# A change to a kernel

A Trainium2 kernel in raw Bass for eight cores. Each change is traced through the code before it is run; then its result is given, and at the end why.

## The inputs

From the reference program:

~~~python
D_MODEL = 1024
BATCH = 16
SEQ = 2048
DEPTH = 1
CHUNK = 64
Q_BLOCK = 128
MIX_WIDTH = D_MODEL
LRU_WIDTH = MIX_WIDTH // 2
LRU_BLOCKS = 8
LRU_BLOCK_DIM = LRU_WIDTH // LRU_BLOCKS
LRU_CONV = 4
LRU_C = 8.0
DIFF_WIDTH = MIX_WIDTH - LRU_WIDTH
DIFF_HEADS = 4
DIFF_VDIM = DIFF_WIDTH // DIFF_HEADS
DIFF_QK = DIFF_VDIM // 2
REL_BUCKETS = 32
REL_MAX_DIST = 128
FFN_MULT = 3
D_FF = FFN_MULT * D_MODEL
FFN_CONV = 3
EPS = 1e-6
SUBLN_EPS = 1e-5
NEG_INF = -1e30
IN_COLS = 2 * LRU_WIDTH + 2 * DIFF_WIDTH + DIFF_WIDTH
kernel_name = "hymba_rglru_diffattn_convffn"
def setup_inputs(seed: int = 0) -> dict:
    key = jax.random.key(seed)
    ks = jax.random.split(key, 24)
    f32 = jnp.float32
    nrm = lambda k, shape, sc: jax.random.normal(k, shape, f32) * sc
    a_c = jax.random.uniform(ks[8], (DEPTH, LRU_WIDTH), f32, 0.9, 0.999)
    a = a_c ** (1.0 / LRU_C)
    lru_lambda = jnp.log(a) - jnp.log1p(-a)
    return {
        "x": nrm(ks[0], (BATCH, SEQ, D_MODEL), 1.0),
        "norm1_g": 1.0 + nrm(ks[1], (DEPTH, D_MODEL), 0.02),
        "w_in": nrm(ks[2], (DEPTH, D_MODEL, IN_COLS), D_MODEL ** -0.5),
        "lru_conv_w": nrm(ks[3], (DEPTH, LRU_CONV, LRU_WIDTH), LRU_CONV ** -0.5),
        "lru_conv_b": nrm(ks[4], (DEPTH, LRU_WIDTH), 0.01),
        "lru_wa": nrm(ks[5], (DEPTH, LRU_BLOCKS, LRU_BLOCK_DIM, LRU_BLOCK_DIM), LRU_BLOCK_DIM ** -0.5),
        "lru_ba": nrm(ks[6], (DEPTH, LRU_BLOCKS, LRU_BLOCK_DIM), 0.01),
        "lru_wx": nrm(ks[7], (DEPTH, LRU_BLOCKS, LRU_BLOCK_DIM, LRU_BLOCK_DIM), LRU_BLOCK_DIM ** -0.5),
        "lru_bx": nrm(ks[9], (DEPTH, LRU_BLOCKS, LRU_BLOCK_DIM), 0.01),
        "lru_lambda": lru_lambda,
        "diff_lq1": nrm(ks[10], (DEPTH, DIFF_QK), 0.1),
        "diff_lk1": nrm(ks[11], (DEPTH, DIFF_QK), 0.1),
        "diff_lq2": nrm(ks[12], (DEPTH, DIFF_QK), 0.1),
        "diff_lk2": nrm(ks[13], (DEPTH, DIFF_QK), 0.1),
        "diff_subln_g": 1.0 + nrm(ks[14], (DEPTH, DIFF_VDIM), 0.02),
        "rel_bias": nrm(ks[15], (REL_BUCKETS, DIFF_HEADS), 0.5),
        "w_out": nrm(ks[16], (DEPTH, MIX_WIDTH, D_MODEL), MIX_WIDTH ** -0.5),
        "norm2_g": 1.0 + nrm(ks[17], (DEPTH, D_MODEL), 0.02),
        "ffn_w_up": nrm(ks[18], (DEPTH, D_MODEL, 2 * D_FF), D_MODEL ** -0.5),
        "ffn_conv_w": nrm(ks[19], (DEPTH, FFN_CONV, D_FF), FFN_CONV ** -0.5),
        "ffn_conv_b": nrm(ks[20], (DEPTH, D_FF), 0.01),
        "ffn_w_down": nrm(ks[21], (DEPTH, D_FF, D_MODEL), D_FF ** -0.5),
        "final_norm_g": 1.0 + nrm(ks[22], (D_MODEL,), 0.02),
    }
~~~

## The kernel

This version passes the check below. Parts that the changes do not touch are left out, as marked.

~~~python
import math
from contextlib import ExitStack
import numpy as np
import concourse.bass as bass
import concourse.mybir as mybir
from concourse.bass_utils import run_bass_kernel_spmd
F32 = mybir.dt.float32
BF16 = mybir.dt.bfloat16
AF = mybir.ActivationFunctionType
ALU = mybir.AluOpType
AX = mybir.AxisListType
NCORES = 8
D = 1024
G = 512
LAMBDA_INIT = 0.8 - 0.6 * math.exp(-0.3 * 0)
EPS = 1e-6
SUBLN_EPS = 1e-5
NRING = 3
KVS = 4
SLACK = 2.0
TW = 516
class Buf:
    __slots__ = ("name", "w", "r")
    def __init__(self, name):
        self.name = name
        self.w = None
        self.r = {}
class Sched:
    NDS = 52
    def __init__(self, nc, stack):
        self.nc = nc
        self.eng = {"pe": nc.tensor, "act": nc.scalar, "dve": nc.vector, "pool": nc.gpsimd, "sp": nc.sync}
        self.prog = {k: [] for k in self.eng}
        self.sems = {}
        for k in ["pe", "act", "dve", "pool"]:
            self.sems[("e", k)] = stack.enter_context(nc.semaphore("s_" + k))
        for i in range(self.NDS):
            self.sems[("d", i)] = stack.enter_context(nc.semaphore("d%d" % i))
        self.ecount = {k: 0 for k in self.eng}
        self.dcount = [0] * self.NDS
        self.dpool = {"sp": list(range(0, 24)), "pool": list(range(24, 52))}
        self.dnext = {"sp": 0, "pool": 0}
        self.waited = {k: {} for k in self.eng}
        self.free_at = {k: 0.0 for k in self.eng}
        self.done_at = {}
        self.wire = {"sp": 0.0, "pool": 0.0}
        self.func_set = None
    def _need(self, eng, reads, writes):
        need = {}
        def add(s, v):
            if need.get(s, 0) < v:
                need[s] = v
        for b in reads:
            if b.w is not None:
                add(*b.w)
        for b in writes:
            if b.w is not None:
                add(*b.w)
            for s, v in b.r.items():
                add(s, v)
        if eng == "pe":
            need.pop(("e", "pe"), None)
        return need
    def _deps(self, eng, need):
        out = []
        for s, v in need.items():
            if self.waited[eng].get(s, 0) >= v:
                continue
            self.waited[eng][s] = v
            out.append((s, v))
        return out
    def _update(self, reads, writes, tok):
        s, v = tok
        for b in reads:
            if b.r.get(s, 0) < v:
                b.r[s] = v
        for b in writes:
            b.w = tok
            b.r = {}
    def start_of(self, eng, reads, writes):
        t = self.free_at[eng]
        for s, v in self._need(eng, reads, writes).items():
            d = self.done_at[(s, v)] + (0.06 if s == ("e", eng) else 0.15)
            if d > t:
                t = d
        return t
    def op(self, eng, fn, reads=(), writes=(), dur=0.5, gap=0.0):
        t = self.start_of(eng, reads, writes)
        waits = self._deps(eng, self._need(eng, reads, writes))
        self.ecount[eng] += 1
        tok = (("e", eng), self.ecount[eng])
        self.prog[eng].append((fn, waits, tok[0], 1))
        self._update(reads, writes, tok)
        self.free_at[eng] = t + dur
        self.done_at[tok] = t + dur + gap
        return tok
    def dma(self, q, out, in_, reads=(), writes=(), nbytes=0, rate=None, **kw):
        rate = rate or (300e3 if q == "sp" else 220e3)
        t = self.start_of(q, reads, writes)
        waits = self._deps(q, self._need(q, reads, writes))
        pool_ = self.dpool[q]
        i = pool_[self.dnext[q] % len(pool_)]
        self.dnext[q] += 1
        s = ("d", i)
        prev = self.dcount[i]
        if prev and self.waited[q].get(s, 0) < prev:
            self.waited[q][s] = prev
            waits.append((s, prev))
            t = max(t, self.done_at[(s, prev)])
        self.dcount[i] += 16
        tok = (s, self.dcount[i])
        self.prog[q].append((lambda e: e.dma_start(out=out, in_=in_, **kw), waits, s, 16))
        self._update(reads, writes, tok)
        self.free_at[q] = t + 0.1
        o = "pool" if q == "sp" else "sp"
        t0 = max(self.wire[q], t)
        dt = nbytes / rate
        share = min(dt, max(0.0, self.wire[o] - t0))
        self.wire[q] = t0 + dt + share
        self.done_at[tok] = self.wire[q] + 4.0
        return tok
    def wait_all(self, eng, toks):
        waits = []
        for s, v in toks:
            if self.waited[eng].get(s, 0) < v:
                self.waited[eng][s] = v
                waits.append((s, v))
        self.prog[eng].append((None, waits, None, 0))
    def emit(self, block):
        def mk(k):
            def body(e):
                for fn, waits, sem, inc in self.prog[k]:
                    for s, v in waits:
                        e.wait_ge(self.sems[s], v)
                    if fn is not None:
                        ins = fn(e)
                        ins.then_inc(self.sems[sem], inc)
            return body
        block.tensor(mk("pe"))
        block.scalar(mk("act"))
        block.vector(mk("dve"))
        block.gpsimd(mk("pool"))
        block.sync(mk("sp"))
class Chain:
    __slots__ = ("gen", "prio", "seq", "req")
    def __init__(self, gen, prio, seq):
        self.gen = gen
        self.prio = prio
        self.seq = seq
        self.req = next(gen, None)
class Flow:
    def __init__(self, sched, pools):
        self.s = sched
        self.pools = {k: list(range(n)) for k, n in pools.items()}
        self.marks = set()
        self.live = []
        self.n = 0
        self.mode = "exp"
    def go(self, gen, prio):
        self.n += 1
        c = Chain(gen, prio, self.n)
        if c.req is not None:
            self.live.append(c)
            self.live.sort(key=lambda c: (c.prio, c.seq))
    def _step(self, c, value=None):
        try:
            c.req = c.gen.send(value)
        except StopIteration:
            c.req = None
            self.live.remove(c)
    def _settle(self):
        moved = True
        while moved:
            moved = False
            for c in list(self.live):
                while c.req is not None and c.req[0] not in ("op", "dma"):
                    k = c.req[0]
                    if k == "get":
                        free = self.pools[c.req[1]]
                        if not free:
                            break
                        self._step(c, free.pop(0))
                    elif k == "put":
                        self.pools[c.req[1]].append(c.req[2])
                        self._step(c)
                    elif k == "need":
                        if c.req[1] not in self.marks:
                            break
                        self._step(c)
                    elif k == "mark":
                        self.marks.add(c.req[1])
                        self._step(c)
                    elif k == "go":
                        g, p = c.req[1], c.req[2]
                        self._step(c)
                        self.go(g, p)
                    elif k == "mode":
                        self.mode = c.req[1]
                        self._step(c)
                    moved = True
    def run(self):
        s = self.s
        while self.live:
            self._settle()
            best = None
            for c in self.live:
                r = c.req
                if r[0] == "op":
                    if r[6] is not None and r[6] != self.mode:
                        continue
                    t = s.start_of(r[1], r[4], r[5])
                elif r[0] == "dma":
                    t = s.start_of(r[1], r[4], r[5])
                else:
                    continue
                key = (round(t, 3), c.prio, c.seq)
                if best is None or key < best[0]:
                    best = (key, c)
            if best is None:
                if self.live:
                    raise RuntimeError("stuck: " + " ".join("%s:%s" % (c.req[0], c.req[1]) for c in self.live))
                break
            c = best[1]
            r = c.req
            if r[0] == "op":
                dur = r[2]
                if r[6] is not None and r[6] != s.func_set:
                    s.func_set = r[6]
                    dur += 1.3
                tok = s.op(r[1], r[3], r[4], r[5], dur, r[7])
            else:
                tok = s.dma(r[1], r[2], r[3], r[4], r[5], r[6], **(r[7] if len(r) > 7 else {}))
            self._step(c, tok)
def t_pe(cols, n=1):
    return n * (cols / 2400.0 + 0.0025)
def t_act(cols):
    return 0.19 + cols / 1200.0
def t_dve(cols, rate=1):
    return 0.16 + cols / (880.0 * (1.6 if rate == 2 else 1.0))
def t_pool(cols, two=True):
    return 0.18 + cols * (0.0021 if two else 0.001)
def o_pe(dur, fn, reads, writes):
    return ("op", "pe", dur, fn, reads, writes, None, 0.15)
def o_act(cols, fn, reads, writes, tset=None):
    return ("op", "act", t_act(cols), fn, reads, writes, tset, 0.1)
def o_dve(cols, fn, reads, writes, rate=1):
    return ("op", "dve", t_dve(cols, rate), fn, reads, writes, None, 0.08)
def o_pool(cols, fn, reads, writes, two=True, dur=None):
    return ("op", "pool", t_pool(cols, two) if dur is None else dur, fn, reads, writes, None, 0.05)
class Pack:
    def __init__(self):
        self.cols = []
        self.off = {}
        self.n = 0
    def add(self, name, arr):
        arr = np.ascontiguousarray(arr, dtype=np.float32).reshape(128, -1)
        self.off[name] = (self.n, arr.shape[1])
        self.cols.append(arr)
        self.n += arr.shape[1]
    def build(self):
        return np.ascontiguousarray(np.concatenate(self.cols, axis=1))
def _rel_bucket_np(rel):
    half = 16
    max_exact = 8
    ret = (rel > 0).astype(np.int32) * half
    n = np.abs(rel)
    nf = np.maximum(n, 1).astype(np.float32)
    large = max_exact + (np.log(nf / max_exact) / math.log(128 / max_exact) * (half - max_exact)).astype(np.int32)
    large = np.minimum(large, half - 1)
    return ret + np.where(n < max_exact, n, large)
def _chunkT(v, nchunk):
    return np.asarray(v, np.float32).reshape(nchunk, 128).T
# ... lines 273 to 314 left out
def slab_of(w):
    k = w.shape[0] // 128
    return w.reshape(k, 128, w.shape[1]).transpose(1, 0, 2).reshape(128, -1)
def build(nseq, S, pk_off, npar, st_off, nst):
    NG = S // G
    ngrp = nseq * NG
    NPRE = min(3, ngrp)
    PRE = [("k", 0), ("q", 0), ("v", 0), ("lrux", 0), ("k", 1), ("v", 1), ("gate", 0), ("k", 2), ("v", 2), ("q", 1)]
    nc = bass.Bass("TRN2", target_bir_lowering=False)
    x_d = nc.dram_tensor("x", [ngrp, 128, 8, G], F32, kind="ExternalInput").ap()
    wa_d = nc.dram_tensor("wa", [19, 128, 4096], F32, kind="ExternalInput").ap()
    wd_d = nc.dram_tensor("wd", [8, 128, 3072], F32, kind="ExternalInput").ap()
    par_d = nc.dram_tensor("params", [128, npar], F32, kind="ExternalInput").ap()
    stg_d = nc.dram_tensor("stage", [128, nst], F32, kind="ExternalInput").ap()
    out_d = nc.dram_tensor("out", [ngrp, 128, 8, G], F32, kind="ExternalOutput").ap()
    sa_d = nc.dram_tensor("wa16", [19, 128, 4096], BF16).ap()
    sh_d = nc.dram_tensor("h16", [128, 8 * G], BF16).ap()
    sd_d = nc.dram_tensor("wd16", [8, 128, 3072], BF16).ap()
    with ExitStack() as st:
        S_ = Sched(nc, st)
        T = lambda name, shape, dt: st.enter_context(nc.sbuf_tensor(name, shape, dt))
        NPOOL = {"G": 6, "N": 6, "L": 9, "O": 1}
        prm = T("prm", [128, npar], F32)
        ring = T("ring", [128, NRING, 4096], BF16)
        KT = T("KT", [128, KVS, 4, G], BF16)
        Va = T("Va", [128, KVS * 4, 4, 130], BF16)
        xp = T("xp", [128, 8, 2, G], F32)
        H = T("H", [128, 2, 8, G], BF16)
# ... lines 343 to 347 left out
        PT = T("PT", [128, 3, G], BF16)
        ob = T("ob", [128, 4, 128], BF16)
        bdw = T("bdw", [128, 2, 4, 128], BF16)
        ident = T("ident", [128, 128], BF16)
        ones = T("ones", [128, 128], F32)
        tG = T("tG", [128, NPOOL["G"], TW], F32)
        tN = T("tN", [128, NPOOL["N"], G], F32)
# ... lines 355 to 360 left out
        banks = [st.enter_context(nc.psum_tensor("pb%d" % i, [128, 512], F32)) for i in range(8)]
        block = st.enter_context(nc.Block())
        def pv(name, a=0, b=None):
            o, n = pk_off[name]
            return prm[:, o + a:o + (n if b is None else b)]
        stg = tG[:].rearrange("p a b -> p (a b)")
        def sv(name):
            o, n = st_off[name]
            return stg[:, o:o + n]
        SM = {}
        smn = [0]
        def smalloc(name, n):
            SM[name] = (smn[0], n)
            smn[0] += n
        def smv(name, a=0, b=None):
            o, n = SM[name]
            return sm[:, o + a:o + (n if b is None else b)]
        for name, n in [("lam", 1), ("neglam", 1), ("e1", 1), ("e2", 1), ("s1", 1), ("s2", 1), ("cneg", 4),
                        ("hba", 4), ("hbx", 4), ("cneg2", 4), ("lnhalf", 1), ("dummy", 1), ("subg2", 1), ("half", 1), ("eps", 1), ("seps", 1),
# ... lines 380 to 399 left out
        b_ob = Buf("ob")
        b_bdw, b_ident, b_ones = Buf("bdw"), Buf("ident"), Buf("ones")
        b_G, b_N, b_L, b_O = (nb(k, NPOOL[k]) for k in "GNLO")
        b_sm = {k: Buf("sm_" + k) for k in SM}
        b_lhalo = nb("lhalo", 4)
        b_lstate = nb("lstate", 4)
        b_fhalo = nb("fhalo", 24)
        b_ps = nb("ps", 8)
        b_out = Buf("out")
        DB = (5, 6, 7)
        SB = (0, 1)
        AC = 2
        out_toks = []
        op = S_.op
        SL_IN, SL_OUT, SL_UP = 0, 5, 7
        b_stage = b_G
# ... lines 416 to 420 left out
        nsmall = pk_off["biasT"][0]
        op("pool", lambda e: e.memset(ones[:], 1.0), writes=[b_ones])
        op("pool", lambda e: e.memset(smv("eps"), EPS), writes=[b_sm["eps"]])
        op("pool", lambda e: e.memset(smv("seps"), SUBLN_EPS), writes=[b_sm["seps"]])
# ... lines 425 to 428 left out
        op("act", lambda e: e.activation(out=smv("dummy"), in_=smv("half"), func=AF.Ln), [b_sm["half"]],
           [b_sm["dummy"]], 1.5)
        S_.func_set = "exp"
        t1 = tO[:, 0, 0:128]
        def setup():
            yield need(("pre_dma",))
            yield o_dve(128, lambda e: e.tensor_copy(out=ident[:], in_=sv("ident")), b_stage, [b_ident])
            for k, nm in enumerate(("lru_wa", "lru_wx")):
                yield o_dve(512, lambda e, k=k, nm=nm: e.tensor_copy(
                    out=bdw[:, k, :, :], in_=sv(nm).rearrange("p (c m) -> p c m", c=4)), b_stage, [b_bdw])
            for k, (a, b) in enumerate((("diff_lq1", "diff_lk1"), ("diff_lq2", "diff_lk2"))):
                s_n, e_n = "s%d" % (k + 1), "e%d" % (k + 1)
                yield o_dve(64, lambda e, a=a, b=b: e.tensor_tensor(out=t1[:, 0:64], in0=sv(a), in1=sv(b),
                                                                    op=ALU.mult), b_stage, [b_O[0]])
                yield o_dve(64, lambda e, s_n=s_n: e.tensor_reduce(out=smv(s_n), in_=t1[:, 0:64], axis=AX.X,
                                                                   op=ALU.add), [b_O[0]], [b_sm[s_n]])
                yield o_act(1, lambda e, s_n=s_n, e_n=e_n: e.activation(out=smv(e_n), in_=smv(s_n), func=AF.Exp),
                            [b_sm[s_n]], [b_sm[e_n]], "exp")
            yield o_dve(1, lambda e: e.tensor_tensor(out=smv("lam"), in0=smv("e1"), in1=smv("e2"), op=ALU.subtract),
                        [b_sm["e1"], b_sm["e2"]], [b_sm["lam"]])
            yield o_dve(1, lambda e: e.tensor_scalar(out=smv("neglam"), in0=smv("lam"), scalar1=-1.0,
                                                     scalar2=-LAMBDA_INIT, op0=ALU.mult, op1=ALU.add),
                        [b_sm["lam"]], [b_sm["neglam"]])
            yield o_act(4, lambda e: e.activation(out=smv("tmp4"), in_=pv("llam"), func=AF.Exp, scale=-1.0),
                        [b_prm], [b_sm["tmp4"]], "exp")
            yield o_act(4, lambda e: e.activation(out=smv("tmp4"), in_=smv("tmp4"), func=AF.Ln, bias=1.0, scale=1.0),
                        [b_sm["tmp4"]], [b_sm["tmp4"]], "exp")
            for dst, src, sb, k in (("cneg2", smv("tmp4"), b_sm["tmp4"], -4.0),
                                    ("cneg", smv("tmp4"), b_sm["tmp4"], -8.0),
                                    ("hba", pv("lba"), b_prm, 0.5), ("hbx", pv("lbx"), b_prm, 0.5),
                                    ("subg2", pv("subg"), b_prm, 1.0 - LAMBDA_INIT), ("farn", pv("farb"), b_prm, -1.0)):
                yield o_dve(4, lambda e, dst=dst, src=src, k=k: e.tensor_scalar(out=smv(dst), in0=src, scalar1=k,
                                                                                scalar2=None, op0=ALU.mult),
                            [sb], [b_sm[dst]])
            for h in range(4):
                yield o_act(256, lambda e, h=h: e.activation(out=pv("biasT", h * 256, h * 256 + 256),
                                                             in_=pv("biasT", h * 256, h * 256 + 256),
                                                             func=AF.Identity, bias=smv("farn", h, h + 1), scale=1.0),
                            [b_sm["farn"], b_bias], [b_bias])
            yield mark(("setup",))
        def go(gen, prio):
            return ("go", gen, prio)
        P_T, P_SMALL, P_EV, P_D, P_BG = 0, 1, 2, 3, 5
        def sooner(*ops, slack=0.0):
            end = lambda k: S_.start_of(ops[k][1], ops[k][4], ops[k][5]) + ops[k][2] - (slack if k == len(ops) - 1 else 0)
            return ops[min(range(len(ops)), key=end)]
        def copy_op(out, in_, reads, writes, cols=G, scale=1.0):
            a_ = o_act(cols, lambda e: e.activation(out=out, in_=in_, func=AF.Copy, scale=scale), reads, writes)
            if scale == 1.0:
                d_ = o_dve(cols, lambda e: e.tensor_copy(out=out, in_=in_), reads, writes)
            else:
                d_ = o_dve(cols, lambda e: e.tensor_scalar(out=out, in0=in_, scalar1=scale, scalar2=None, op0=ALU.mult),
                           reads, writes)
            return sooner(a_, d_)
        def first_of(g):
            return g % NG == 0
        def rstd_tail(acc):
            bk = yield get("bank")
            bank = DB[bk]
            yield o_pe(t_pe(4 * G), lambda e: e.matmul(banks[bank][:], lhsT=ones[:], rhs=tN[:, acc, :], start=True,
                                                       stop=True),
                       [b_ones, b_N[acc]], [b_ps[bank]])
            yield put("N", acc)
            return (yield from rstd_of(bk))
        def rstd_of(bk):
            bank = DB[bk]
            rb = yield get("N")
            yield o_act(G, lambda e: e.activation(out=tN[:, rb, :], in_=banks[bank][:], func=AF.Ln, scale=1.0 / D,
                                                  bias=smv("eps")),
                        [b_ps[bank], b_sm["eps"]], [b_N[rb]], "exp")
            yield put("bank", bk)
            yield o_act(G, lambda e: e.activation(out=tN[:, rb, :], in_=tN[:, rb, :], func=AF.Exp, scale=-0.5),
                        [b_N[rb]], [b_N[rb]], "exp")
            return rb
        def square_add(src, b_src, key, i, st_, on_act, add_dve=False):
            sq = yield get("N")
            a_ = o_act(G, lambda e: e.activation(out=tN[:, sq, :], in_=src, func=AF.Square), [b_src], [b_N[sq]])
            p_ = o_pool(G, lambda e: e.tensor_tensor(out=tN[:, sq, :], in0=src, in1=src, op=ALU.mult), [b_src], [b_N[sq]])
            yield a_ if on_act else sooner(a_, p_, slack=SLACK)
            if i:
                yield need((key, "sq", i - 1))
            if i == 0:
                st_["acc"] = sq
            else:
                acc = st_["acc"]
                fn = lambda e: e.tensor_tensor(out=tN[:, acc, :], in0=tN[:, acc, :], in1=tN[:, sq, :], op=ALU.add)
                d_, p_ = (o_(G, fn, [b_N[acc], b_N[sq]], [b_N[acc]]) for o_ in (o_dve, o_pool))
                yield d_ if add_dve else sooner(d_, p_, slack=SLACK)
                yield put("N", sq)
            yield mark((key, "sq", i))
        def scale_chunks(src_of, gname, hd, rb, key):
            for d in range(8):
                src, b_src = src_of(d)
                yield o_dve(G, lambda e, d=d, src=src: e.scalar_tensor_tensor(
                    out=hd[0][:, d, :], in0=src, scalar=pv(gname, d, d + 1), in1=tN[:, rb, :], op0=ALU.mult,
                    op1=ALU.mult), [b_src, b_N[rb], b_prm], [hd[1][d]])
            yield put("N", rb)
            yield mark(key)
        def x_src(tag, g, d):
            sl = xslots[(tag, g)]
            if len(sl) == 8:
                return tL[:, sl[d], 0:G], b_L[sl[d]]
            return xp[:, sl[d // 2], d % 2, :], b_x[sl[d // 2]][d % 2]
        def x_load(tag, g):
            sl = []
            for i in range(4):
                s_ = yield get("x")
                sl.append(s_)
                yield ("dma", "sp", xp[:, s_, :, :], x_d[g, :, 2 * i:2 * i + 2, :], [], b_x[s_], 512 << 10)
            xslots[(tag, g)] = sl
            yield mark((tag, g))
        def stage_load(i, half):
            sb = yield get("st")
            yield ("dma", "sp", xp[:, 4 + 2 * sb:6 + 2 * sb, :, :].rearrange("p a b c -> p (a b c)"),
                   wa_d[i, :, half * 2048:half * 2048 + 2048], [], b_x[4 + 2 * sb] + b_x[5 + 2 * sb], 1 << 20)
            staged[(i, half)] = sb
            yield mark(("st", i, half))
        staged = {}
        def stage_load_l(i):
            sl = []
            for d in range(8):
                sl.append((yield get("L")))
            assert sl == list(range(sl[0], sl[0] + 8))
            for half in range(2):
                a_ = sl[4 * half]
                yield ("dma", "sp", tL[:, a_:a_ + 4, 0:G],
                       wa_d[i, :, half * 2048:half * 2048 + 2048].rearrange("p (a b) -> p a b", a=4), [],
                       b_L[a_:a_ + 4], 1 << 20)
                staged[(i, half)] = sl[4 * half:4 * half + 4]
                yield mark(("st", i, half))
        def x_chain():
            for g in range(1, NPRE):
                yield from x_load("n1", g)
                if g > 1:
                    yield ("go", keep_h(g), P_D)
            yield from x_loader()
        def keep_h(g):
            yield need(("h1e", g))
            yield ("dma", "sp", sh_d, HT[g][0].rearrange("p a b -> p (a b)"), HT[g][1], [b_sh], 1 << 20)
            for kd in ("lrux", "gate", "q"):
                yield need(("u", kd, g - 1, 3))
            yield ("dma", "sp", HT[1][0].rearrange("p a b -> p (a b)"), sh_d, [b_sh], HT[1][1], 1 << 20)
            yield mark(("h1", g))
        def opening():
# ... lines 573 to 584 left out
            for n, (kind, i) in enumerate(slabs):
                if n in fresh and n > 2:
                    for half in range(2):
                        yield from stage_load(i, half)
# ... lines 589 to 594 left out
        def store_slab(m, i):
            yield need(("slab", m))
            r = pre_ring[i]
            yield ("dma", "sp", sa_d[i], rv(r)[:, 0:4096], b_rv(r), [b_sa[i]], 1 << 20)
            yield mark(("stored", i))
        def x_loader():
            for g in range(ngrp):
                if g > 0:
                    yield need(("load_res", g))
                yield from x_load("res", g)
                if NPRE <= g + 2 < ngrp:
                    yield from x_load("n1", g + 2)
        HT = [(H[:, 0], b_H[0]), (H[:, 1], b_H[1]), (aT[:, 0:8, :], b_aT[0:8]), (aT[:, 8:16, :], b_aT[8:16])]
        def h_of(g, early):
            return HT[g] if early or g == 0 else HT[1]
        def norm1(g, tag, early):
            hd = h_of(g, early)
            yield need((tag, g))
            st_ = {}
            key = (tag + "s", g)
            for d in range(8):
                src, b_src = x_src(tag, g, d)
                yield from square_add(src, b_src, key, d, st_, early, g < 2)
            rb = yield from rstd_tail(st_["acc"])
            if not early:
                for kd in ("lrux", "gate", "q"):
                    yield need(("u", kd, g - 1, 3))
# ... lines 622 to 627 left out
        def rv(r):
            return ring[:, r, :] if r < NRING else aT[:, 16:24, :].rearrange("p a b -> p (a b)")
        def b_rv(r):
            return [b_ring[r]] if r < NRING else b_aT[16:24]
        def mm8(bank, r, c, hd):
            def f(e):
                for kk in range(8):
                    last = e.matmul(banks[bank][:], lhsT=rv(r)[:, kk * 512 + c * 128:kk * 512 + (c + 1) * 128],
                                    rhs=hd[0][:, kk, :], start=(kk == 0), stop=(kk == 7))
                return last
            return o_pe(t_pe(G, 8), f, b_rv(r) + hd[1], [b_ps[bank]])
        def mmv(bank, r, t, hd):
            def f(e):
                for kk in range(8):
                    last = e.matmul(banks[bank][:], lhsT=hd[0][:, kk, t * 128:(t + 1) * 128],
                                    rhs=rv(r)[:, kk * 512:(kk + 1) * 512], start=(kk == 0), stop=(kk == 7))
                return last
            return o_pe(t_pe(G, 8), f, b_rv(r) + hd[1], [b_ps[bank]])
        def mmo(bank, r, c):
            def f(e):
                for kk in range(8):
                    last = e.matmul(banks[bank][:], lhsT=rv(r)[:, kk * 512 + c * 128:kk * 512 + (c + 1) * 128],
                                    rhs=mixT[:, kk, :], start=(kk == 0), stop=(kk == 7))
                return last
            return o_pe(t_pe(G, 8), f, b_rv(r) + b_mix, [b_ps[bank]])
        def mmd(bank, r, part):
            def f(e):
                for kk in range(8 * part, 8 * part + 8):
                    last = e.matmul(banks[bank][:], lhsT=rv(r)[:, kk * 128:(kk + 1) * 128], rhs=aT[:, kk, :],
                                    start=(kk == 0), stop=(kk == 23))
                return last
            return o_pe(t_pe(G, 8), f, b_rv(r) + b_aT[8 * part:8 * part + 8], [b_ps[bank]])
        def fin_q(g, h, bk):
            bank = DB[bk]
            if g > 0:
                yield need(("tq", g - 1, h))
            for c in range(2):
                lo, hi = c * 64, c * 64 + 64
                yield copy_op(qz[lo:hi, h, c, :], banks[bank][lo:hi, :], [b_ps[bank]], [b_q[h]], G, 0.125)
            yield put("bank", bk)
            yield mark(("q", g, h))
        def fin_k(g, h, bk):
            bank = DB[bk]
            if g >= KVS:
                yield need(("tq", g - 1, h))
            yield copy_op(KT[:, g % KVS, h, :], banks[bank][:], [b_ps[bank]], [b_K[g % KVS][h]])
            yield put("bank", bk)
            yield mark(("k", g, h))
        def fin_v(g, t, bk):
            bank = DB[bk]
            if g >= KVS:
                yield need(("tpv", g - 1, 3))
            yield copy_op(Va[:, (g % KVS) * 4 + t, :, 0:128], banks[bank][:].rearrange("p (h e) -> p h e", h=4),
                          [b_ps[bank]], [b_V[g % KVS][t]])
            yield put("bank", bk)
            yield mark(("v", g, t))
        def fin_gate(g, c, bk):
            bank = DB[bk]
            if g > 0:
                yield need(("lru", g - 1, c))
            yield o_act(G, lambda e: e.activation(out=gg[:, c, :], in_=banks[bank][:], func=AF.Gelu_apprx_tanh),
                        [b_ps[bank]], [b_gg[c]], "gelu")
            yield put("bank", bk)
            yield mark(("gg", g, c))
        def back_to_exp():
            return o_act(1, lambda e: e.activation(out=smv("dummy"), in_=smv("half"), func=AF.Ln), [b_sm["half"]],
                         [b_sm["dummy"]], "exp")
        def gate_alone(g):
            yield need(("u", "gate", g, 0))
            if g > 0:
                yield need(("lru", g - 1, 3))
            yield ("mode", "gelu")
            for c in range(4):
                yield need(("gg", g, c))
                yield need(("tanh", g, c))
            yield ("mode", "exp")
            yield back_to_exp()
# ... lines 705 to 749 left out
        def lru(g, c, xc):
# ... lines 751 to 762 left out
            for which, hb in ((0, "hba"), (1, "hbx")):
# ... lines 764 to 769 left out
                yield o_pe(t_pe(G), lambda e, which=which, bank=bank: e.matmul(
                    banks[bank][:], lhsT=bdw[:, which, c, :], rhs=xcb[:, lk, :], start=True, stop=True),
                           [b_bdw, b_xcb[lk]], [b_ps[bank]])
                yield o_act(G, lambda e, bank=bank, t_=t_, hb=hb: e.activation(
                    out=tL[:, t_, 0:G], in_=banks[bank][:], func=AF.Tanh, scale=0.5, bias=smv(hb, c, c + 1)),
                            [b_ps[bank], b_sm[hb]], [b_L[t_]], "gelu")
                yield put("bank", bk)
            yield put("lru", lk)
# ... lines 778 to 788 left out
            def a(dst, src, func, extra, **kw):
                return o_act(G, lambda e: e.activation(out=tL[:, dst, 0:G], in_=tL[:, src, 0:G], func=func, **kw),
                             [b_L[src]] + extra, [b_L[dst]], "exp")
# ... lines 792 to 814 left out
        def fin_upg(f, fc, bk):
            bank = DB[bk]
            gb = yield get("G")
            if first_of(f):
                yield o_dve(2, lambda e: e.memset(tG[:, gb, 0:2], 0.0), [], [b_G[gb]])
            else:
                yield o_pool(2, lambda e: e.tensor_copy(out=tG[:, gb, 0:2], in_=fhalo[:, fc, :]), [b_fhalo[fc]],
                             [b_G[gb]], dur=0.45)
            yield o_act(G, lambda e: e.activation(out=tG[:, gb, 2:514], in_=banks[bank][:], func=AF.Copy),
                        [b_ps[bank]], [b_G[gb]])
            w = lambda j: pv("fcw", fc * 3 + j, fc * 3 + j + 1)
            ga = yield get("G")
            yield o_act(G, lambda e: e.activation(out=tG[:, ga, 0:G], in_=banks[bank][:], func=AF.Identity, scale=w(2),
                                                  bias=pv("fcb", fc, fc + 1)), [b_ps[bank], b_prm], [b_G[ga]])
            yield put("bank", bk)
            yield o_pool(2, lambda e: e.tensor_copy(out=fhalo[:, fc, :], in_=tG[:, gb, 512:514]), [b_G[gb]],
# ... lines 831 to 839 left out
        def fin_val(f, fc, bk):
            bank = DB[bk]
            yield need(("gelu", f, fc // 4))
            yield o_dve(G, lambda e: e.tensor_tensor(out=aT[:, fc, :], in0=banks[bank][:], in1=aT[:, fc, :],
                                                     op=ALU.mult), [b_ps[bank], b_aT[fc]], [b_aT[fc]])
            yield put("bank", bk)
            yield mark(("val", f, fc))
        res_state = {}
        def fin_res(kind, f, d, bk):
            bank = DB[bk]
            yield need(("res", f))
            s_, k = xslots[("res", f)][d // 2], d % 2
            xs = xp[:, s_, k, :]
            yield o_dve(G, lambda e: e.tensor_tensor(out=xs, in0=banks[bank][:], in1=xs, op=ALU.add),
                        [b_ps[bank], b_x[s_][k]], [b_x[s_][k]])
            yield put("bank", bk)
            st_ = res_state.setdefault((kind, f), {})
            yield from square_add(xs, b_x[s_][k], (kind, f), d, st_, True, kind == "down" and f == ngrp - 1)
            if d < 7:
                return
# ... lines 860 to 870 left out
            for i in range(4):
# ... lines 872 to 877 left out
                tk = yield ("dma", "sp", out_d[f, :, 2 * i:2 * i + 2, :], xp[:, sl[i], :, :], b_x[sl[i]], [b_out],
                            512 << 10)
                out_toks.append(tk)
                yield put("x", sl[i])
            yield put("N", rb)
        def attention(g, pace):
# ... lines 884 to 892 left out
            for n, (h, j, c) in enumerate(tiles):
                if pace is not None:
                    yield need(("d", pace(n / len(tiles))))
                s_ = yield get("S")
                bank = SB[s_]
                i0 = max(0, j - qt * 4)
                N = (4 - i0) * 128
                slot = (base + j // 4) % KVS
                jj = j % 4
                yield o_pe(t_pe(N), lambda e, bank=bank, N=N, slot=slot, h=h, jj=jj, c=c, i0=i0: e.matmul(
                    banks[bank][:, 0:N], lhsT=KT[:, slot, h, jj * 128:(jj + 1) * 128], rhs=qz[:, h, c, i0 * 128:G],
                    start=True, stop=True), [b_K[slot][h], b_q[h]], [b_ps[bank]])
                if j == nj - 1 and c == 1:
                    yield mark(("tq", g, h))
                yield go(tile(g, n, h, j, c, s_, i0, N, slot, nj, n == len(tiles) - 1), P_T)
        def tile(g, n, h, j, c, s_, i0, N, slot, nj, last_tile):
# ... lines 909 to 917 left out
            if wn:
                bias_ap = pv("biasT", h * 256 + boff, h * 256 + boff + wn)
                yield o_dve(wn, lambda e: e.tensor_tensor(out=banks[bank][:, 0:wn], in0=banks[bank][:, 0:wn],
                                                          in1=bias_ap, op=ALU.add), [b_ps[bank], b_bias], [b_ps[bank]])
            p = yield get("PT")
            yield o_act(N, lambda e: e.activation(out=PT[:, p, 0:N], in_=banks[bank][:, 0:N], func=AF.Exp),
                        [b_ps[bank]], [b_PT[p]], "exp")
            yield put("S", s_)
            if n:
                yield need(("pv", g, n - 1))
            if j == 0 and c == 0 and (g, h) != (0, 0):
                yield need(("acc", g - 1, 3) if h == 0 else ("acc", g, h - 1))
            def f(e):
                for il in range(i0, 4):
                    ab, off = (AC + c, il * 130) if il < 3 else (AC + 2, c * 130)
                    st_flag = j == 0 and (il == 0 or (il == 3 and c == 0))
                    last = e.matmul(banks[ab][:, off:off + 129], lhsT=PT[:, p, (il - i0) * 128:(il - i0 + 1) * 128],
                                    rhs=Va[:, slot * 4 + j % 4, h, 0:129], start=st_flag, stop=(j == qt * 4 + il),
                                    skip_group_check=True)
                return last
            wb = [b_ps[AC + c], b_ps[AC + 2]] if i0 < 3 else [b_ps[AC + 2]]
            yield o_pe(t_pe(129, 4 - i0), f, [b_PT[p], b_V[slot][j % 4]], wb)
            yield put("PT", p)
            yield mark(("pv", g, n))
            if j == nj - 1 and c == 1:
                yield mark(("tpv", g, h))
                yield go(head_norm(g, h), P_SMALL)
        def head_norm(g, h):
            rs3 = smv("rs").rearrange("p (c r) -> p c r", c=2)
            for c in range(2):
                src = banks[AC + c][:, 0:390].rearrange("p (r w) -> p r w", w=130)[:, :, 128:129]
                dst = smv("rs", 4 * c, 4 * c + 3).rearrange("p (r o) -> p r o", o=1)
                yield o_dve(3, lambda e, src=src, dst=dst: e.reciprocal(out=dst, in_=src), [b_ps[AC + c]],
                            [b_sm["rs"]])
            src = banks[AC + 2][:, 0:260].rearrange("p (r w) -> p r w", w=130)[:, :, 128:129]
            yield o_dve(2, lambda e, src=src: e.reciprocal(out=rs3[:, :, 3:4], in_=src), [b_ps[AC + 2]], [b_sm["rs"]])
            yield o_dve(4, lambda e: e.tensor_scalar(out=smv("rs2n"), in0=smv("rs", 4, 8), scalar1=smv("neglam"),
                                                     scalar2=None, op0=ALU.mult), [b_sm["rs"], b_sm["neglam"]],
# ... lines 956 to 958 left out
            yield o_dve(384, lambda e: e.tensor_tensor(
                out=o3[:, 0:3, :], in0=banks[AC][:, 0:390].rearrange("p (r w) -> p r w", w=130)[:, :, 0:128],
                in1=smv("rs", 0, 3).unsqueeze(2).to_broadcast([128, 3, 128]), op=ALU.mult), [b_ps[AC], b_sm["rs"]],
                        [b_O[o]])
            yield o_dve(128, lambda e: e.tensor_scalar(out=o3[:, 3, :], in0=banks[AC + 2][:, 0:128],
                                                       scalar1=smv("rs", 3, 4), scalar2=None, op0=ALU.mult),
                        [b_ps[AC + 2], b_sm["rs"]], [b_O[o]])
            for il in range(4):
                src = banks[AC + 1][:, il * 130:il * 130 + 128] if il < 3 else banks[AC + 2][:, 130:258]
                bb = b_ps[AC + 1] if il < 3 else b_ps[AC + 2]
                yield o_dve(128, lambda e, il=il, src=src: e.scalar_tensor_tensor(
                    out=o3[:, il, :], in0=src, scalar=smv("rs2n", il, il + 1), in1=o3[:, il, :], op0=ALU.mult,
# ... lines 971 to 986 left out
            bk = yield get("bank")
            bank = DB[bk]
            pbf = banks[bank][:].bitcast(BF16)
            def f(e):
                for il in range(4):
                    last = e.transpose(pbf[:, il * 128:(il + 1) * 128], ob[:, il, :], ident[:])
                return last
            yield o_pe(t_pe(128, 4), f, [b_ob, b_ident], [b_ps[bank]])
            yield put("ob", 0)
            if g > 0:
                yield need(("u", "wout", g - 1, 7))
            yield o_act(G, lambda e: e.activation(out=mixT[:, 4 + h, :], in_=pbf[:, 0:G], func=AF.Identity,
                                                  scale=smv("subg2")), [b_ps[bank], b_sm["subg2"]], [b_mix[4 + h]])
            yield put("bank", bk)
            yield mark(("mixa", g, h))
        units = []
        def add(kind, g, idxs):
            for i in idxs:
                units.append((kind, g, i))
        def window(f):
            g = f + 1
# ... lines 1008 to 1029 left out
        def slab_key(u):
            kind, g, i = u
            if kind in ("lrux", "gate", "q", "k", "v"):
                return ("a", SL_IN + ("lrux", "gate", "q", "k", "v").index(kind))
            if kind == "wout":
                return ("a", SL_OUT + i // 4)
            if kind == "upg":
                return ("a", SL_UP + i // 4)
            if kind == "val":
                return ("a", SL_UP + 6 + i // 4)
            return ("d", i)
        slabs = []
        slab_no = []
        for i, u in enumerate(units):
            k = slab_key(u)
            if k in slabs and (i < npre_units or u[0] in ("k", "v") and u[1] < NPRE):
                slab_no.append(slabs.index(k))
                continue
            if not slabs or slab_no[-1] != len(slabs) - 1 or slabs[-1] != k:
                slabs.append(k)
            slab_no.append(len(slabs) - 1)
        slab_end = {n: i for i, n in enumerate(slab_no)}
        pos = {u: i for i, u in enumerate(units)}
        ring_of = {}
        fresh = set()
        seen = set()
        for n, key in enumerate(slabs):
            if key[0] == "a" and key not in seen:
                seen.add(key)
                fresh.add(n)
        n_pre = max(slab_no[:npre_units]) + 1
        pre_ring = {}
        PRE_RING = {0: (0, None), 1: (2, None), 2: (1, None), 3: (3, None), 4: (3, 3)}
        def loader():
            for n, (kind, i) in enumerate(slabs):
                if n in PRE_RING:
                    r, behind = PRE_RING[n]
                    if behind is not None:
                        yield need(("slab_end", behind))
                else:
                    r = yield get("ring")
                if n in fresh:
                    for half in range(2):
# ... lines 1073 to 1078 left out
                        else:
                            src = xp[:, 4 + 2 * sb:6 + 2 * sb, :, :].rearrange("p a b c -> p (a b c)")
                            b_src = b_x[4 + 2 * sb] + b_x[5 + 2 * sb]
                        if n == 0 and half == 1:
                            yield o_act(2048, lambda e, dst=dst, src=src: e.activation(out=dst, in_=src, func=AF.Copy),
                                        b_src, b_rv(r))
# ... lines 1085 to 1096 left out
                    pre_ring[i] = r
                    if n not in (0, 1, 2, 4):
                        yield ("dma", "sp", sa_d[i], rv(r)[:, 0:4096], b_rv(r), [b_sa[i]], 1 << 20)
                    continue
                if kind == "a":
                    yield ("dma", "sp", ring[:, r, :], sa_d[i], [b_sa[i]], [b_ring[r]], 1 << 20)
                elif b_sd[i].w is None:
                    yield ("dma", "pool", ring[:, r, 0:3072], wd_d[i], [], [b_ring[r]], 3 << 19,
                           {"max_dma_last_dim": 4096})
# ... lines 1106 to 1110 left out
        def give_back(n, r):
            yield need(("stored", slabs[n][1]))
            if r < NRING:
                yield put("ring", r)
        def store_down(i, r):
            yield ("dma", "sp", sd_d[i], ring[:, r, 0:3072], [b_ring[r]], [b_sd[i]], 3 << 18)
        FIN = {"q": fin_q, "k": fin_k, "v": fin_v, "gate": fin_gate, "lrux": fin_lrux, "upg": fin_upg, "val": fin_val}
        abreast = set()
        def dense():
            for i, (kind, g, k) in enumerate(units):
                n = slab_no[i]
                yield need(("slab", n))
                r = ring_of[n]
                early = i < npre_units or kind in ("k", "v") and g < NPRE
                hb = h_of(g, early)
                if kind in ("q", "k", "v", "gate", "lrux"):
                    yield need(("h1e" if early or g < 2 else "h1", g))
                elif kind == "wout" and k == 0:
                    for j in range(4):
                        yield need(("mixa", g, j))
# ... lines 1131 to 1133 left out
                if (kind, g, k) in abreast:
                    continue
                if i + 2 < len(units) and k == 0 and (kind == "upg" or (kind, g) == ("k", 0)):
                    hd = hb if kind == "k" else HT[0]
                    bks = []
                    for c in range(3):
                        bks.append((yield get("bank")))
                        abreast.add((kind, g, c))
                    for kk in range(8):
                        def f(e, kk=kk, bks=bks, r=r, hd=hd):
                            for c in range(3):
                                last = e.matmul(banks[DB[bks[c]]][:],
                                                lhsT=rv(r)[:, kk * 512 + c * 128:kk * 512 + (c + 1) * 128],
                                                rhs=hd[0][:, kk, :], start=(kk == 0), stop=(kk == 7))
                            return last
                        yield o_pe(t_pe(G, 3), f, b_rv(r) + [hd[1][kk]], [b_ps[DB[b]] for b in bks])
                    for c in range(3):
                        yield mark(("u", kind, g, c))
# ... lines 1152 to 1154 left out
                bk = yield get("bank")
                bank = DB[bk]
                if kind in ("q", "k", "gate", "lrux"):
                    yield mm8(bank, r, k, hb)
                elif kind == "v":
                    yield mmv(bank, r, k, hb)
                elif kind == "wout":
                    yield mmo(bank, r, k % 4)
                elif kind in ("upg", "val"):
                    yield mm8(bank, r, k % 4, HT[0])
                else:
                    for part in range(3):
                        for fc in range(8 * part, 8 * part + 8):
                            yield need(("val", g, fc))
                        yield mmd(bank, r, part)
                if slab_end[n] == i:
                    yield mark(("slab_end", n))
                    if n in PRE_RING and n != 3:
                        yield ("go", give_back(n, r), P_D)
                    elif r < NRING:
                        yield put("ring", r)
                yield mark(("u", kind, g, k))
                yield mark(("d", i))
                if kind in FIN:
                    yield go(FIN[kind](g, k, bk), P_EV)
                else:
                    yield go(fin_res(kind, g, k, bk), P_EV)
                if kind == "q" and k == 3 and g + 1 < ngrp or (kind == "val" and k == 23):
                    yield mark(("load_res", g if kind == "val" else -1))
                if kind == "val" and k == 23:
                    yield mark(("load_res", g + 1))
        WEIGHT = {"upg": 0.2, "val": 1.4, "wout": 1.1, "down": 4.6, "lrux": 0.3, "gate": 0.3, "q": 1.0, "k": 1.0,
                  "v": 1.0}
        weight = [0.0]
        for kind, g, i in units:
            weight.append(weight[-1] + WEIGHT[kind])
        def pacer(p0, p1):
            def pace(x):
                w = weight[p0] + x * (weight[p1] - weight[p0])
                p = p0
                while p < p1 and weight[p + 1] <= w:
                    p += 1
                return p
            return pace
        fl = Flow(S_, {"bank": 3, "S": 2, "PT": 3, "ring": NRING, "x": 8, "lru": 2, "ob": 1, "st": 2, **NPOOL})
        fl.pools["x"] = [0, 1, 2, 3]
        fl.pools["ring"] = []
        fl.go(setup(), P_SMALL)
        fl.go(opening(), P_D)
        fl.go(loader(), P_D)
        fl.go(dense(), P_D)
        for g in range(ngrp):
            p0 = max(pos[("q", g, 3)], pos[("k", g, 3)], pos[("v", g, 3)])
            if g + 1 < ngrp:
                p1 = pos[("q", g + 1, 0)]
            else:
                p1 = pos[("down", g - 1, 0)] if g > 0 else p0 + 1
            p1 = max(p0 + 1, p1 - (4 if g + 1 < ngrp else 8))
            if g < NPRE:
                fl.go(norm1(g, "n1", True), -1)
            else:
                fl.go(norm1(g, "n1", False), P_SMALL)
            fl.go(attention(g, pacer(p0, p1) if g else None), P_T)
        fl.go(gate_alone(0), P_EV)
        for f in range(ngrp):
            for half in range(2):
                g = f + 1
                fl.go(gelu_batch(f, half, g if half == 0 and 1 <= g < ngrp else None), P_EV)
        fl.run()
        S_.wait_all("sp", out_toks)
        S_.emit(block)
    return nc, S_
_CACHE = {}
def layout(inputs, nseq, S, ncores):
    pk, stp = pack_params(inputs)
    params = pk.build()
    stage = stp.build()
    key = (nseq, S)
    if key not in _CACHE:
        _CACHE[key] = build(nseq, S, pk.off, pk.n, stp.off, stp.n)[0]
    nc = _CACHE[key]
    f32 = lambda a: np.asarray(a, np.float32)
    x = f32(inputs["x"])
    w_in, w_out = f32(inputs["w_in"][0]), f32(inputs["w_out"][0])
    w_up, w_dn = f32(inputs["ffn_w_up"][0]), f32(inputs["ffn_w_down"][0])
    cols = [w_in[:, i * 512:(i + 1) * 512] for i in range(5)] + [w_out[:, i * 512:(i + 1) * 512] for i in range(2)]
    cols += [w_up[:, i * 512:(i + 1) * 512] for i in range(12)]
    wa = np.ascontiguousarray(np.stack([slab_of(c) for c in cols]))
    wd = np.ascontiguousarray(np.stack([slab_of(w_dn[:, i * 128:(i + 1) * 128]) for i in range(8)]))
    in_maps = []
    for c in range(ncores):
        xs = x[c * nseq:(c + 1) * nseq].reshape(nseq * S // G, G, 8, 128).transpose(0, 3, 2, 1)
        in_maps.append({"x": np.ascontiguousarray(xs), "wa": wa, "wd": wd, "params": params, "stage": stage})
    return nc, in_maps
def _run(inputs, nseq, S, ncores):
    nc, in_maps = layout(inputs, nseq, S, ncores)
    res = run_bass_kernel_spmd(nc, in_maps, core_ids=list(range(ncores)))
    outs = [np.asarray(r["out"], np.float32).reshape(nseq * S // G, 128, 8, G).transpose(0, 3, 2, 1).reshape(nseq, S, D)
            for r in res.results]
    return np.ascontiguousarray(np.concatenate(outs, axis=0))
def kernel(**inputs):
    x = inputs["x"]
    B, S, _ = x.shape
    nseq = B // NCORES
    return _run(inputs, nseq, S, NCORES)
~~~

## The check

Each version is built for the chip and then run in the instruction-level simulator with its race detector on. The run must end, and the outputs must be finite and agree with the reference within bounds. A version can fail by a data race, a semaphore race, a deadlock, NaN or inf, wrong values, a read of memory that it has not written, or a refusal by the build. The simulator fills memory that was never written with NaN and refuses most reads of bytes that still belong to an earlier tile. The race detector takes semaphore waits and drains, with what follows from them, as order. Queue order serves between TensorE's matmuls and transposes, except in the row-tile case below; on another engine it does not order a compute instruction's write after an earlier compute instruction's read, whatever the distance. It also counts as data races, when nothing orders them, two engines on one PSUM bank and 32-partition quadrant, reads included; two matmuls from different row tiles of one tiling mode into one bank and quadrant; and two Pool instructions in which different Q7 cores both read or both write the same 16 partitions, the cores being counted from each operand's start partition. A wait on an engine's compute instruction covers its earlier compute instructions. Most reads of SBUF or PSUM bytes last written under another tensor's name are refused, padding included.

## Change 1, to the kernel above

~~~diff
--- before.py
+++ after.py
@@ -18,6 +18,10 @@
 NRING = 3
 KVS = 4
 SLACK = 2.0
+FILL = 0.85
+FILL_OPEN, FILL_MIN = 0.7, 2.2
+OPENING_US = 330.0
+FILL_US = 4 * 128 / 2400.0
 TW = 516
 class Buf:
     __slots__ = ("name", "w", "r")
@@ -156,6 +160,7 @@
         self.live = []
         self.n = 0
         self.mode = "exp"
+        self.filler = None
     def go(self, gen, prio):
         self.n += 1
         c = Chain(gen, prio, self.n)
@@ -198,6 +203,15 @@
                         self.mode = c.req[1]
                         self._step(c)
                     moved = True
+    def fill(self, until):
+        s = self.s
+        free = s.free_at["pe"]
+        if until - free < (FILL_OPEN if free < OPENING_US else FILL_MIN):
+            return
+        t, fn, reads, writes = min((self.filler(i) for i in self.pools["bank"]), key=lambda c: c[0], default=(until,) * 4)
+        k = int(FILL * (until - t) / FILL_US)
+        if k > 0:
+            s.op("pe", fn(k), reads, writes, k * FILL_US)
     def run(self):
         s = self.s
         while self.live:
@@ -224,6 +238,8 @@
             r = c.req
             if r[0] == "op":
                 dur = r[2]
+                if r[1] == "pe" and self.filler is not None:
+                    self.fill(s.start_of("pe", r[4], r[5]))
                 if r[6] is not None and r[6] != s.func_set:
                     s.func_set = r[6]
                     dur += 1.3
@@ -1197,6 +1213,16 @@
                 return p
             return pace
         fl = Flow(S_, {"bank": 3, "S": 2, "PT": 3, "ring": NRING, "x": 8, "lru": 2, "ob": 1, "st": 2, **NPOOL})
+        def filler(bk):
+            bank = DB[bk]
+            def fn(k):
+                def f(e):
+                    for i in range(k):
+                        last = e.matmul(banks[bank][:, 0:128], lhsT=ones[:], rhs=ones[:], start=True, stop=True)
+                    return last
+                return f
+            return S_.start_of("pe", [b_ones], [b_ps[bank]]), fn, [b_ones], [b_ps[bank]]
+        fl.filler = filler
         fl.pools["x"] = [0, 1, 2, 3]
         fl.pools["ring"] = []
         fl.go(setup(), P_SMALL)
~~~

### Trace

1. The diff, hunk by hunk.
- Constants `FILL`, `FILL_OPEN`, `FILL_MIN`, `OPENING_US`, `FILL_US`: Python floats, `FILL_US` = 512/2400 = 0.2133.
- `Flow.__init__` gains `self.filler = None`.
- `Flow.fill` picks one entry of `self.pools["bank"]` and issues one extra `s.op("pe", ...)` of k matmuls; it touches `s_pe`, `ecount["pe"]` and `free_at["pe"]`.
- `Flow.run` calls `fill` before every chosen `pe` op.
- `filler(bk)` writes `banks[DB[bk]][:, 0:128]` (banks 5, 6, 7) from `ones` and `ones`, reads `[b_ones]`, writes `[b_ps[bank]]`.

2. Does the Python of `fill` run? The `min` uses `key=lambda c: c[0]`, so the closures are never compared. With an empty pool the default is `(until,) * 4`, so t = until, k = 0, and nothing is issued. With free = 100.0, until = 101.0 and t = 100.0, the gap 1.0 exceeds 0.7 and k = int(0.85/0.2133) = 3. With free = 400.0 and until = 403.0, k = int(2.55/0.2133) = 11. If t exceeds until, k is zero or negative. Since `k > 0` guards the call, `last` in `f` is always bound. `start_of` looks up `done_at[(s, v)]`, and `op` and `dma` record every token there, the filler's included.

3. Are the operands legal? `ones` is `[128, 128]` F32 in SBUF, and the output is 128 fp32 columns at offset 0 of one bank over 128 partitions. The Trainium skill, page "PSUM — Partial Sum Buffer", states that one matmul output fits in one bank of 512 fp32 columns and that TensorE, transposes apart, writes fp32; 128 columns fit. Both operands are fp32 with K = 128 and M = 128, the full array, so no row tiling is involved. The same tensor serves as `lhsT` and `rhs`, and both are reads. No memory is allocated.

4. Who writes `ones` before the first filler? `op("pool", lambda e: e.memset(ones[:], 1.0), writes=[b_ones])` runs in Python before `fl.run()`, so `b_ones.w` holds a pool token. `_need` adds `b.w` for every read, so the first filler waits on `s_pool` unless TensorE already waited for that value. The memset covers the whole tensor under the name `ones`. The results are 128.0, which is finite.

5. Can a filler hit a bank that holds live data? `fill` iterates only over the free list. `get` does `free.pop(0)`, so a held bank is absent, including the bank of the op about to be issued. In each printed user, `put("bank", bk)` follows the last read:
- `rstd_of`: the `Ln` read, then the put.
- `fin_q`: both copies, then the put.
- `fin_k`, `fin_v`, `fin_gate`, `fin_val`, `fin_res`: one read, then the put.
- `fin_upg`: two ScalarE reads, then the put.
- `lru`: the `Tanh` read, then the put.
- `head_norm`: the read of `pbf[:, 0:G]`, then the put.
A generator reaches `put` only after `s.op` has recorded the read, so `b_ps[bank].r` is complete by then. The score banks 0 and 1 and the accumulators 2, 3 and 4 lie outside `DB`. The bank handling of `fin_lrux` and part of `dense` and `lru` is left out.

6. Is the filler's write ordered after those reads? For writes, `_need` adds `b.w` and every `b.r` item. Suppose bank 6 was last read by ScalarE at count 40 and VectorE at count 55, as `fin_q` can produce. The filler then gets `wait_ge(s_act, 40)` and `wait_ge(s_dve, 55)` in front of its first matmul, unless `waited["pe"]` already covers them, in which case an earlier wait on the same queue does. No reader overlaps the filler in that bank.

7. The filler's `_update` sets `b.w = tok` and `b.r = {}`. Does the next real writer lose its waits? If it is a matmul, `need.pop(("e", "pe"))` drops the filler token, and the act and dve waits already sit earlier in the TensorE queue. The PSUM page states that matmuls start and complete in program order, and the check accepts queue order between TensorE instructions outside row tiling. The printed matmuls into `DB` banks all take 128 rows. A later reader waits for the real matmul's token, which is higher than the filler's, and a wait covers earlier instructions of that engine.

8. Does the filler leave data or written-bits that alter a result? It sets `start=True, stop=True`, so each matmul is a closed group. The next users begin with `start=(kk == 0)` or `start=True` and write `banks[bank][:]`, all 512 columns, which clears the bits and overwrites. The transposes write `pbf[:, 0:512]`, the first 1024 bytes, covering the filler's 512 bytes, and the read is `pbf[:, 0:G]`. The name of the tensor is the same `pb%d`.

9. A filler may fall in the middle of an open group. `mmd` runs parts 0, 1 and 2 as separate ops with kk 0–7, 8–15 and 16–23; the filler between them uses another bank, and `start` clears bits only in the bank written. In the abreast loop all three banks are held for kk = 0 to 7, the pool is empty, and k = 0. The attention groups in banks 2 to 4 stay untouched.

10. Do the semaphore counts hold? Each filler increments `ecount["pe"]` once, and `emit` attaches `then_inc(s_pe, 1)` to `last`. Later tokens are derived from the same counter. Every wait names a token issued earlier in the single Python order, so the device has no cycle. The order "fill, then the chosen op" is safe because `s.op` recomputes `_need` afterwards.

11. The schedule shifts. A filler ends at t + 0.85·(until − t), before `until`, and t is at least `free_at["pe"]`, so the chosen op's start is unchanged. One effect remains: after `b.r = {}` and the popped pe token, `start_of` for the next writer of that bank uses `free_at` only, which already exceeds the readers' finish. Later TensorE ops start after the chosen op anyway. Pools, marks, `mode` and `func_set` are not modified, so the order of real ops, the `sooner` choices and `assert sl == list(range(...))` see the same times.

12. The opening. The first `pe` op is the matmul in `rstd_tail`, which holds one bank; with free = 0 and until at, say, 20, k is about 79, into a bank with no history. It waits only on the memset. The staging area is `tG` in SBUF and is not touched. `S_.func_set` concerns ScalarE only.

13. Weighing. The riskiest new access is the filler's write into a bank just released while ScalarE or VectorE may still be reading it. It is closed by `for s, v in b.r.items(): add(s, v)` together with `writes=[b_ps[bank]]` and the restriction to `self.pools["bank"]`. The read of `ones` is closed by `b_ones`, and accumulation groups are closed by the bank separation. No printed line leads to a fault, so the version is expected to pass.

Verdict before the run: it passes the check (chance of passing: 90 in 100).

### Result

The version passed the check.

## Why change 1 passed

A near version failed with a data race:

~~~text
PsumBankConflict: PSUM bank conflict (core 0): DVE READ(pb4) and the earlier PE WRITE(pb4) both use PSUM bank 4, partitions 0-31, and nothing orders them: the earlier instruction is PE instruction #497 and engine DVE is only synchronized with PE instructions through #486.
Prior Instruction I-633 :  PE Matmult out=[dt.float32@pb4_set+384:[[512, 128], [1, 128]]] in=[dt.float32@ones_set:[[128, 128], [1, 128]], dt.float32@ones_set:[[128, 128], [1, 128]]] start_tensor_calc=False stop_tensor_calc=True tile_size=(128, 128) tile_position=(0, 0)  update:S[s_pe]++1
[cut]
~~~

From that version to this one:

~~~diff
--- before.py
+++ after.py
@@ -204,4 +204,13 @@
                         self._step(c)
                     moved = True
+    def fill(self, until):
+        s = self.s
+        free = s.free_at["pe"]
+        if until - free < (FILL_OPEN if free < OPENING_US else FILL_MIN):
+            return
+        t, fn, reads, writes = min((self.filler(i) for i in self.pools["bank"]), key=lambda c: c[0], default=(until,) * 4)
+        k = int(FILL * (until - t) / FILL_US)
+        if k > 0:
+            s.op("pe", fn(k), reads, writes, k * FILL_US)
     def run(self):
         s = self.s
@@ -231,9 +240,5 @@
                 dur = r[2]
                 if r[1] == "pe" and self.filler is not None:
-                    wait = s.start_of("pe", r[4], r[5]) - s.free_at["pe"]
-                    k = int(FILL * wait / FILL_US)
-                    if wait > (FILL_OPEN if s.free_at["pe"] < OPENING_US else FILL_MIN):
-                        fn, reads = self.filler(k)
-                        s.op("pe", fn, reads, (), k * FILL_US)
+                    self.fill(s.start_of("pe", r[4], r[5]))
                 if r[6] is not None and r[6] != s.func_set:
                     s.func_set = r[6]
@@ -1209,14 +1214,13 @@
             return pace
         fl = Flow(S_, {"bank": 3, "S": 2, "PT": 3, "ring": NRING, "x": 8, "lru": 2, "ob": 1, "st": 2, **NPOOL})
-        def filler(k):
-            first = not filled
-            filled.append(k)
-            def f(e):
-                for i in range(k):
-                    last = e.matmul(banks[AC + 2][:, 384:512], lhsT=ones[:], rhs=ones[:], start=first and i == 0,
-                                    stop=True, skip_group_check=True)
-                return last
-            return f, [b_ones]
-        filled = []
+        def filler(bk):
+            bank = DB[bk]
+            def fn(k):
+                def f(e):
+                    for i in range(k):
+                        last = e.matmul(banks[bank][:, 0:128], lhsT=ones[:], rhs=ones[:], start=True, stop=True)
+                    return last
+                return f
+            return S_.start_of("pe", [b_ones], [b_ps[bank]]), fn, [b_ones], [b_ps[bank]]
         fl.filler = filler
         fl.pools["x"] = [0, 1, 2, 3]
~~~

The place most exposed is the filler's PSUM write, which could meet a ScalarE or VectorE access to the same bank. Two lines keep it right. `self.pools["bank"]` limits the target to a released entry of `DB = (5, 6, 7)`, and `writes` = `[b_ps[bank]]` makes `_need` add `b.w` and every `b.r` item, so TensorE waits for the bank's last readers. The next real matmul follows in queue order, which the check accepts, and its readers wait on its higher token.

The near version wrote `banks[AC + 2][:, 384:512]`, bank 4, and called `s.op("pe", fn, reads, (), k * FILL_US)` with no declared writes. The message names that matmul: I-633, output `pb4_set+384`, PE instruction #497, while DVE was synchronized only through #486. The DVE reader is not named; it is likely one of the `head_norm` reads of `banks[AC + 2]`, which stay within columns 0 to 259 and, in the printed lines, wait for TensorE only through the token in `b_ps[AC + 2]`. The columns are disjoint, yet the rule, from the check and from the Trainium skill, page "PSUM — Partial Sum Buffer", counts by bank and quadrant, not by address; message and page agree. Those `head_norm` reads stand in the passing version too, where only the declared `tile` matmuls write bank 4 in the printed code. A chip run: not run.

The trace in hindsight. Steps 5 and 6 decided it: free `DB` banks only, with `b_ps[bank]` declared as written. Step 11 holds there: the filler clears `b.r`, so the bank's next matmul no longer counts `done_at + 0.15` for those readers, but the filler itself started no earlier than that, so `free_at["pe"]` already covers it. The ordering rests on `_need` in any case, not on these estimates. Step 12 guessed the first `pe` op and `until` = 20, since `opening` is partly left out. Step 5 left `fin_lrux`, `dense` and `lru` open; the pass settles them for this simulated schedule.

To carry over. When dummy matmuls are added to keep TensorE busy, check that their PSUM bank is declared as written to the dependency tracker and is not held by a live user; unused columns of a live bank still collide with another engine's access when nothing orders the two, because conflicts count by bank and quadrant.
